# A change to a kernel

A Trainium2 kernel in raw Bass. Each change is traced through the code before it is run; then its result is given, and at the end why.

## The inputs

From the reference program:

~~~python
D_MODEL = 1024
BATCH = 1
SEQ = 512
DEPTH = 1
GRID_W = 64
NA_HEADS = 8
NA_HEAD_DIM = 64
NA_WIDTH = NA_HEADS * NA_HEAD_DIM
WIN_H_MAX = 8
WIN_W = 16
GLA_HEADS = 4
GLA_DK = 64
GLA_DV = 128
GLA_KEY_WIDTH = GLA_HEADS * GLA_DK
GLA_VAL_WIDTH = GLA_HEADS * GLA_DV
GLA_GATE_RANK = 16
GLA_GATE_NORMALIZER = 16.0
GLA_CHUNK = 64
MIX_WIDTH = NA_WIDTH + GLA_VAL_WIDTH
IN_SIZES = (NA_WIDTH, NA_WIDTH, NA_WIDTH, GLA_KEY_WIDTH, GLA_KEY_WIDTH, GLA_VAL_WIDTH, GLA_VAL_WIDTH, GLA_GATE_RANK, GLA_GATE_RANK)
IN_PROJ_WIDTH = sum(IN_SIZES)
N_GROUPS = 4
EXPERTS_PER_GROUP = 8
N_EXPERTS = N_GROUPS * EXPERTS_PER_GROUP
TOP_K_IN_GROUP = 2
D_FF_EXPERT = 512
RMS_EPS = 1e-6
kernel_name = 'hybrid_na_gla_hiermoe_encoder'
_drawn_inputs = setup_inputs
def setup_inputs(seed: int = 0) -> dict:
    key = jax.random.key(seed)
    ks = jax.random.split(key, 20)
    nrm = lambda k, shape, scale: jax.random.normal(k, shape, jnp.float32) * scale
    L = DEPTH
    return {
        'x': nrm(ks[0], (BATCH, SEQ, D_MODEL), 1.0),
        'norm_mix_g': 1.0 + nrm(ks[1], (L, D_MODEL), 0.01),
        'w_in': nrm(ks[2], (L, D_MODEL, IN_PROJ_WIDTH), D_MODEL ** -0.5),
        'w_g2_f': nrm(ks[3], (L, GLA_GATE_RANK, GLA_KEY_WIDTH), GLA_GATE_RANK ** -0.5),
        'b_g_f': nrm(ks[4], (L, GLA_KEY_WIDTH), 0.1),
        'w_g2_b': nrm(ks[5], (L, GLA_GATE_RANK, GLA_KEY_WIDTH), GLA_GATE_RANK ** -0.5),
        'b_g_b': nrm(ks[6], (L, GLA_KEY_WIDTH), 0.1),
        'gla_norm_g': 1.0 + nrm(ks[7], (L, GLA_DV), 0.01),
        'rpb': nrm(ks[8], (L, NA_HEADS, 2 * WIN_H_MAX - 1, 2 * WIN_W - 1), 0.02),
        'w_out': nrm(ks[9], (L, MIX_WIDTH, D_MODEL), MIX_WIDTH ** -0.5),
        'norm_ffn_g': 1.0 + nrm(ks[10], (L, D_MODEL), 0.01),
        'w_grp': nrm(ks[11], (L, D_MODEL, N_GROUPS), D_MODEL ** -0.5),
        'b_grp': nrm(ks[12], (L, N_GROUPS), 0.01),
        'w_exp': nrm(ks[13], (L, D_MODEL, N_EXPERTS), D_MODEL ** -0.5),
        'b_exp': nrm(ks[14], (L, N_EXPERTS), 0.01),
        'w_gate': nrm(ks[15], (L, N_EXPERTS, D_MODEL, D_FF_EXPERT), D_MODEL ** -0.5),
        'w_up': nrm(ks[16], (L, N_EXPERTS, D_MODEL, D_FF_EXPERT), D_MODEL ** -0.5),
        'w_down': nrm(ks[17], (L, N_EXPERTS, D_FF_EXPERT, D_MODEL), D_FF_EXPERT ** -0.5),
        'final_norm_g': 1.0 + nrm(ks[18], (D_MODEL,), 0.01),
    }
def setup_inputs(seed=0):
    import zlib
    import numpy as np
    out = dict(_drawn_inputs(seed))
    spreads = {}
    factors = {'norm_mix_g': 2.865,
     'b_g_f': 2.755,
     'gla_norm_g': 6.659,
     'rpb': 8.0,
     'norm_ffn_g': 3.817,
     'b_grp': 5.223,
     'b_exp': 5.499,
     'final_norm_g': 5.814}
    for name, (base, spread) in spreads.items():
        noise = np.random.default_rng([zlib.crc32(name.encode()), seed]).standard_normal(out[name].shape)
        drawn = base * np.exp(spread * noise) if base else spread * noise
        out[name] = __import__('jax').numpy.asarray(drawn.astype(out[name].dtype))
    for name, factor in factors.items():
        out[name] = (out[name] * factor).astype(out[name].dtype)
    return out
~~~

## The kernel

This version passes the check below. Parts that the changes do not touch are left out, as marked.

~~~python
from contextlib import ExitStack
import concourse.bass as bass
from concourse import mybir
ALU = mybir.AluOpType
ACT = mybir.ActivationFunctionType
AX = mybir.AxisListType
F32 = mybir.dt.float32
BF16 = mybir.dt.bfloat16
U32 = mybir.dt.uint32
I32 = mybir.dt.int32
P = 128
D = 1024
T = 512
TT = T // P
KC = D // P
GRID_W = 64
ROWS = T // GRID_W
WIN_W = 16
NA_HEADS, NA_DIM = 8, 64
PAIRS = NA_HEADS // 2
BLK_W = P // ROWS
BLOCKS = GRID_W // BLK_W
KEY_W = 2 * BLK_W
NKEY = KEY_W * ROWS
KEY_START = [min(max(b * BLK_W - WIN_W // 2, 0), GRID_W - KEY_W) for b in range(BLOCKS)]
BIAS_VAR = [0, 1, 1, 2]
RPB_H, RPB_W = 2 * ROWS - 1, 2 * WIN_W - 1
RPB_RUN = RPB_W * (ROWS - 1) + KEY_W + WIN_W
RPB_PAD = WIN_W
GLA_HEADS, DK, DV = 4, 64, 128
CHUNK = 64
NCH = T // CHUNK
HP = GLA_HEADS // 2
RANK = 16
GROUPS, PER_GROUP = 4, 8
EXPERTS = GROUPS * PER_GROUP
FF = 512
FC = FF // P
SLOTS = 64
RING = 3
UNITS = 10
SETS = 4
LAST = EXPERTS - 1
PIECES = 4
EPS = 1e-6
NEG = -1e30
LOWEST = -3e38
UNIT_BANKS = 2
GV_UNITS = range(5, 9)
GR_FIRST = range(9, 9 + UNIT_BANKS)
V_BANKS = [6, 7, 0, 1]
GLA_BANK = [0] * 6 + [2, 3]
POOL_TILES = 2
Y_BANK = [7, 1]
IN_NQ, IN_NK, IN_NV, IN_GQK, IN_GV, IN_GR, IN_LR = 0, 512, 1024, 1536, 2048, 2560, 3072
def unit_bank(n):
    return 2 + n - GV_UNITS[0] if n in GV_UNITS else n % UNIT_BANKS
def ff_chunk(k):
    return slice(256 * (k // 2) + k % 2, 256 * (k // 2) + 256, 2)
def words(kib):
    return int(kib * 256)
def mixer_and_moe(nc, x, rpb, w_in, w_g2, b_g, gla_g, g_mix, w_out, g_ffn, g_ffn_T, w_r, b_r, w_gate, w_up, w_down, g_fin,
                  c_small, c_mask, c_scan, c_tok, out, limit=SLOTS):
    with ExitStack() as ctx:
        arena = ctx.enter_context(nc.sbuf_tensor("arena", [P, words(219)], F32))
        pbank = [ctx.enter_context(nc.psum_tensor(f"bank{i}", [P, 512], F32)) for i in range(8)]
        upper_b = ctx.enter_context(nc.sbuf_tensor("upper_b", [P, P], BF16))
        ones_b = ctx.enter_context(nc.sbuf_tensor("ones_b", [P, P], BF16))
        both_b = ctx.enter_context(nc.sbuf_tensor("both_b", [P, TT, EXPERTS], BF16))
        y_tok = nc.dram_tensor("y_tok", [2 * T * 2, D // 2], F32).ap()
        def sem(name):
            return ctx.enter_context(nc.semaphore(name))
        def at(kib, *shape):
            n = 1
            for s in shape:
                n *= s
            v = arena[:, words(kib):words(kib) + n]
            if len(shape) == 2:
                return v.rearrange("p (a b) -> p a b", b=shape[1])
            if len(shape) == 3:
                return v.rearrange("p (a b c) -> p a b c", b=shape[1], c=shape[2])
            return v
        hT = at(0, KC, T)
        w_buf = [at(16, KC, 512), at(32, KC, 512)]
        bias = at(48, NA_HEADS, 3, NKEY)
        na_v = at(72, 2 * BLOCKS - 1, 512)
# ... lines 87 to 92 left out
        xs = at(102, TT, D)
        gb = at(102, 4, T)
        k_rows = at(102, 4, TT, P)
        q_rel = at(110, 4, T)
        rpb_run = at(118, NA_HEADS, RPB_RUN)
        k_rel = at(118, 4, T)
        o_junk = at(118, 16, DV)
        vT = at(110, PAIRS, T)
        k_dec = at(126, 4, T)
        o_rows = at(126, TT, 512)
        w_og = [at(102, KC // 4, D), at(179, KC // 4, D)]
        w_on = at(112, KC // 2, D)
        q_exp = at(134, 4, T)
        scan_keep = at(140, T)
# ... lines 107 to 130 left out
        def take(n):
            v = small[:, pos[0]:pos[0] + n]
            pos[0] += n
            return v
        ident, upper, causal, iota = take(128), take(128), take(64), take(SLOTS)
# ... lines 136 to 149 left out
        def rtake(*shape):
            n = 1
            for s in shape:
                n *= s
            v = rt[:, rpos[0]:rpos[0] + n]
            rpos[0] += n
            assert rpos[0] <= 768
            if len(shape) == 2:
                v = v.rearrange("p (a b) -> p a b", b=shape[1])
            return v
# ... lines 160 to 176 left out
        def gate_unit(e):
            return at(unit_kib[3 * e % UNITS], KC, FF)
        def up_unit(e):
            return at(unit_kib[(3 * e + 1) % UNITS], KC, FF)
        def wrapped(e):
            return 3 * e % UNITS == UNITS - 1
        def gate_and_up(e, k, cols):
            gate = gate_unit(e)[:, k, cols]
            step = words(unit_kib[(3 * e + 1) % UNITS] - unit_kib[3 * e % UNITS])
            return bass.AP(gate.tensor, gate.offset, [gate.ap[0], [step, 2], gate.ap[-1]])
        def down_unit(e):
            return at(unit_kib[(3 * e + 2) % UNITS], FC, D)
# ... lines 189 to 218 left out
        xT_done, hT_act, hT_vec = sem("xT_done"), sem("hT_act"), sem("hT_vec")
        unit_done, unit_evicted = sem("unit_done"), sem("unit_evicted")
        gates_done, z_done, abs_done, expa_done = sem("gates_done"), sem("z_done"), sem("abs_done"), sem("expa_done")
        softp_done, g_done, scan_done, d1_done = sem("softp_done"), sem("g_done"), sem("scan_done"), sem("d1_done")
        e12_done, q_rel_done, k_rel_done, d3_done = sem("e12_done"), sem("q_rel_done"), sem("k_rel_done"), sem("d3_done")
        e3_done, dec_done, e4_done = sem("e3_done"), sem("dec_done"), sem("e4_done")
        k_dec_done, q_exp_done = sem("k_dec_done"), sem("q_exp_done")
        r_step, rg_done, bias_done = sem("r_step"), sem("rg_done"), sem("bias_done")
        kT_done, k_rows_done, scores_done = sem("kT_done"), sem("k_rows_done"), sem("scores_done")
        st_zero, sb_copied, st_done = sem("st_zero"), sem("sb_copied"), sem("st_done")
        state_done, state_used = sem("state_done"), sem("state_used")
        o_done, oss_done, oms_done, oroot_done = sem("o_done"), sem("oss_done"), sem("oms_done"), sem("oroot_done")
        orstd_done, y_done, yg_done, yg_evicted = sem("orstd_done"), sem("y_done"), sem("yg_done"), sem("yg_evicted")
        v_done, v_act, v_vec = sem("v_done"), sem("v_act"), sem("v_vec")
        s_done, s_added, nmax_done = sem("s_done"), sem("s_added"), sem("nmax_done")
        exp_done, rsum_done, p_scaled = sem("exp_done"), sem("rsum_done"), sem("p_scaled")
        pT_done, pT_evicted, pv_done, yn_evicted = sem("pT_done"), sem("pT_evicted"), sem("pv_done"), sem("yn_evicted")
        wout_in, g2_in, gf_in = sem("wout_in"), sem("g2_in"), sem("gf_in")
        wo_done, x1_done = sem("wo_done"), sem("x1_done")
        xr_done, res_pool = sem("xr_done"), sem("res_pool")
# ... lines 239 to 268 left out
        def x1_by_chunk(t):
            return x1[:, t].rearrange("p (q k) -> p k q", k=KC)
# ... lines 271 to 273 left out
        groups = [("lr", None, IN_LR), ("gqk", 0, IN_GQK), ("gv", 1, IN_GV), ("gr", 0, IN_GR),
                  ("nq", 1, IN_NQ), ("nk", 0, IN_NK), ("nv", 1, IN_NV)]
        @block.sync
        def _(sp):
# ... lines 278 to 285 left out
            for g in (1, 2):
                sp.dma_start(w_buf[groups[g][1]], win_d[:, :, groups[g][2]:groups[g][2] + 512]).then_inc(win_in[g], 16)
            for h in range(NA_HEADS):
                run = bass.AP(rpb.tensor, h * RPB_H * RPB_W, [[1, BLK_W], [RPB_W, ROWS], [1, RPB_RUN]])
                sp.dma_start(rpb_run[:, h], run).then_inc(bias_in, 16)
            sp.dma_start(mask.rearrange("p a b -> p (a b)"), c_mask).then_inc(bias_in, 16)
            sp.dma_start(scan_keep, c_scan).then_inc(late_in, 16)
            sp.dma_start(gla_gb, gla_g.broadcast_to((P, DV))).then_inc(late_in, 16)
            sp.dma_start(b_r_sb, b_r.broadcast_to((P, GROUPS + EXPERTS))).then_inc(late_in, 16)
            sp.dma_start(tok_c, c_tok).then_inc(late_in, 16)
            for g in range(3, 7):
                sp.wait_ge(unit_done, 1 + 4 * (g - 2))
                sp.dma_start(w_buf[groups[g][1]], win_d[:, :, groups[g][2]:groups[g][2] + 512]).then_inc(win_in[g], 16)
            sp.wait_ge(state_done, NCH - 1)
            sp.dma_start(w_og[0], wout_d[:, KC // 2:3 * KC // 4]).then_inc(wog_in, 16)
# ... lines 301 to 306 left out
            def flat(w):
                return w.rearrange("p k f -> p (k f)")
            def load_g(e):
                sp.dma_start(flat(gate_unit(e)), flat(wg_d[e])).then_inc(wg_in[e % SETS], 16)
            def load_u(e):
                sp.dma_start(flat(up_unit(e)), flat(wu_d[e])).then_inc(wu_in[e % SETS], 16)
            def load_d(e):
                sp.dma_start(down_unit(e).rearrange("p (h c) d -> p h (c d)", h=2), wd_d[e]).then_inc(wd_in[e % SETS], 16)
            sp.wait_ge(unit_done, 25)
            load_g(0)
            load_u(0)
            load_d(0)
            sp.wait_ge(yg_done, GLA_HEADS)
            sp.wait_ge(v_done, 2 * BLOCKS - 1)
            sp.dma_start(w_on, wout_d[:, 0:KC // 2]).then_inc(wout_in, 16)
            sp.wait_ge(pv_done, 4 * PAIRS)
            sp.wait_ge(og_done, 2 * TT)
            load_g(1)
            load_u(1)
            load_d(1)
# ... lines 327 to 333 left out
            for part in range(2):
                sp.wait_ge(gu_done if part else gu_half_done, 1)
                sp.dma_start(up_unit(3)[:, halves[part]], wu_d[3][:, halves[part]]).then_inc(wu_in[3], 16)
            load_d(3)
# ... lines 338 to 354 left out
            for k in range(2):
                for s in range(RING):
                    sp.wait_ge(y_stored[s], 16 * len(range(s, EXPERTS - 1 + k, RING)))
                for t in range(TT):
                    sp.dma_start(got[k][:, t], y_tok_d[k, t]).then_inc(later_in[t] if k else sooner_in, 16)
            sp.wait_ge(most_done, 1)
            general = sp.value_load(most[0:1, 0:1], min_val=0, max_val=T)
# ... lines 362 to 379 left out
        def _(pe):
# ... lines 381 to 387 left out
            count = [0]
            def unit(lhs, rhs):
                n = count[0]
                if n in GV_UNITS:
                    pe.wait_ge(z_done, n - GV_UNITS[0] + 1)
                elif n in GR_FIRST:
                    pe.wait_ge(unit_evicted, n - len(GV_UNITS) - UNIT_BANKS + 1)
                elif n >= UNIT_BANKS:
                    pe.wait_ge(unit_evicted, n - UNIT_BANKS + 1)
                for k in range(KC):
                    m = pe.matmul(pbank[unit_bank(n)][:], lhs(k), rhs(k), start=(k == 0), stop=(k == KC - 1))
                m.then_inc(unit_done, 1)
                count[0] += 1
            def weights_stationary(g, m):
                w = w_buf[groups[g][1]]
                unit(lambda k: w[:, k, m * P:(m + 1) * P], lambda k: hT[:, k])
            def tokens_stationary(g, t):
                w = w_buf[groups[g][1]]
                unit(lambda k: hT[:, k, t * P:(t + 1) * P], lambda k: w[:, k])
            pe.wait_ge(win_in[0], 16)
            for k in range(KC):
                j = 32 * (k % 4)
                pe.wait_ge(hT_act if k % 2 else hT_vec, k // 2 + 1)
                m = pe.matmul(pbank[0][j:j + 32], w_lr[:, k], hT[:, k], start=(k < 4), stop=(k >= 4))
            m.then_inc(unit_done, 1)
            count[0] += 1
            pe.wait_ge(win_in[1], 16)
            weights_stationary(1, 0)
            pe.wait_ge(unit_evicted, 1)
            pe.wait_ge(consts_in, 48)
            for m in range(4):
# ... lines 419 to 435 left out
            def scores(d):
                for j in range(NCH // 2):
                    for hp in range(HP):
                        for n in (2 * j, 2 * j + 1):
                            for par in range(2):
                                rows = slice(64 * par, 64 * par + 64)
                                c = (hp * (NCH // 2) + j) * CHUNK
                                mm = pe.matmul(pbank[2 + 2 * d + par][64 * (n % 2):64 * (n % 2) + 64, c:c + CHUNK],
                                               k_rel[rows, 2 * d + hp, n * CHUNK:(n + 1) * CHUNK],
                                               q_rel[rows, 2 * d + hp, n * CHUNK:(n + 1) * CHUNK], start=True, stop=True)
                mm.then_inc(scores_done, 1)
            for d in range(2):
                scores(d)
# ... lines 449 to 475 left out
            def o_bank(t, par):
                return pbank[2 + 2 * par + t // 2]
            def o_cols(t, hp):
                return slice((t % 2) * 256 + hp * DV, (t % 2) * 256 + (hp + 1) * DV)
# ... lines 480 to 500 left out
            NU = PAIRS * BLOCKS
            def na_scores(i):
                pair, b = divmod(i, BLOCKS)
                if i >= 2:
                    pe.wait_ge(s_added, 2 * (i - 1))
                for par in range(2):
                    rows = slice(64 * par, 64 * par + 64)
                    k0 = KEY_START[b] * ROWS
                    mm = pe.matmul(pbank[2 + 2 * (i % 2) + par][:, 0:NKEY], na_q[rows, pair, b * P:(b + 1) * P],
                                   na_k[rows, pair, k0:k0 + NKEY], start=True, stop=True)
                mm.then_inc(s_done, 1)
            pe.wait_ge(win_in[6], 16)
            for m in range(2):
                weights_stationary(6, m)
            pe.wait_ge(y_done, 16)
            pe.wait_ge(unit_evicted, 21)
            na_scores(0)
            na_scores(1)
            for h in range(GLA_HEADS):
                if h >= 2:
                    pe.wait_ge(yg_evicted, h - 1)
                for t in range(TT):
                    mm = pe.transpose(pbank[6 + h % 2][:, t * P:(t + 1) * P], o_rows[:, t, h * DV:(h + 1) * DV], ident)
                mm.then_inc(yg_done, 1)
            for m in range(2, 4):
                weights_stationary(6, m)
            na_scores(2)
            na_scores(3)
            pe.wait_ge(unit_evicted, 25)
            pe.wait_ge(yg_evicted, GLA_HEADS)
            for i in range(2 * BLOCKS - 1):
                if i >= 4:
                    pe.wait_ge(v_vec if i % 2 else v_act, i // 2 - 1)
                for m in range(PAIRS):
                    mm = pe.transpose(pbank[V_BANKS[i % 4]][:, m * P:(m + 1) * P], vT[:, m, i * 64:i * 64 + P], ident)
                mm.then_inc(v_done, 1)
            pe.wait_ge(v_act, BLOCKS - 1)
            def gla_share(n):
                j, part = divmod(n, 2)
                if n == 0:
                    pe.wait_ge(wog_in, 32)
                if part == 0:
                    if GLA_BANK[j]:
                        pe.wait_ge(s_added, 2 * (NU - 1))
                    elif j >= 1:
                        pe.wait_ge(og_added, j)
                t, half = divmod(j, 2)
                for k in (2 * part, 2 * part + 1):
                    mm = pe.matmul(pbank[GLA_BANK[j]][:], yT[:, KC // 2 + k, t * P:(t + 1) * P],
                                   w_og[part][:, k % 2, half * 512:(half + 1) * 512], start=(k == 0), stop=(k == KC // 2 - 1))
                if part == 1:
                    mm.then_inc(og_done, 1)
            for i in range(2, NU + 4):
# ... lines 554 to 566 left out
                                              probs[u % 4][:, par, c * P:(c + 1) * P], ident)
                    mm.then_inc(pT_done, 1)
                if 0 <= i - 3 < NU:
                    u = i - 3
                    pair, b = divmod(u, BLOCKS)
                    pe.wait_ge(pT_evicted, u + 1)
                    if u == 0:
                        pe.wait_ge(v_act, BLOCKS)
                        pe.wait_ge(v_vec, BLOCKS - 1)
                    if b == 0 and pair >= 2:
                        pe.wait_ge(yn_evicted, pair - 1)
                    v0 = KEY_START[b] * ROWS // 64
                    for c in range(2):
                        for par in range(2):
                            h = 2 * pair + par
# ... lines 582 to 587 left out
            def out_proj(t, half):
                if t >= 2:
                    pe.wait_ge(x1_done, 2 * (t - 2) + half + 1)
                for k in range(KC // 2):
                    mm = pe.matmul(pbank[2 * (t % 2) + half][:], yT[:, k, t * P:(t + 1) * P],
                                   w_on[:, k, half * 512:(half + 1) * 512], start=(k == 0), stop=(k == KC // 2 - 1))
                mm.then_inc(wo_done, 1)
            def x1_T(t):
                pe.wait_ge(x1_done, 2 * (t + 1))
                if t >= 1:
                    pe.wait_ge(h2T_act, t)
                    pe.wait_ge(h2T_vec, t)
                for k in range(KC):
                    mm = pe.transpose(pbank[4 + k // 4][:, (k % 4) * P:(k % 4 + 1) * P], x1[:, t, k * P:(k + 1) * P], ident)
                mm.then_inc(h2T_done, 1)
            def router(t):
                pe.wait_ge(h2T_act, t + 1)
                pe.wait_ge(h2T_vec, t + 1)
                if t >= 2:
                    pe.wait_ge(lg_evicted, t - 1)
                for k in range(KC):
                    mm = pe.matmul(pbank[6 + t % 2][:, 0:GROUPS + EXPERTS], hT2[t % 2][:, k], wr_sb[:, k],
                                   start=(k == 0), stop=(k == KC - 1))
                mm.then_inc(lg_done, 1)
            pe.wait_ge(yn_evicted, PAIRS)
            pe.wait_ge(wout_in, 16)
            pe.wait_ge(og_added, 6)
            def keep_clock(n):
                for _ in range(n):
                    pe.matmul(pbank[1][:, 0:P], ident, ident, start=True, stop=True)
# ... lines 618 to 644 left out
            def pick_rows(e, t0, t1):
                if t0 == 0:
                    pe.wait_ge(picked, e + 1)
                for t in range(t0, t1):
                    for k in range(KC):
                        for i in range(3):
                            mm = pe.matmul(pbank[3][:, k * SLOTS:(k + 1) * SLOTS], h2_part[t][i][:, k], pick[e % RING][:, t],
                                           start=(t == 0 and k == 0 and i == 0), stop=(t == TT - 1 and k == KC - 1 and i == 2))
                if t1 == TT:
                    mm.then_inc(xt_done, 1)
# ... lines 655 to 673 left out
            def hidden_T(e):
                pe.wait_ge(hid_done, e + 1)
                pe.nop(nofuse=True)
                for cc in range(2):
                    mm = pe.transpose(pbank[4][:, cc * P:(cc + 1) * P], hid[e % RING][:, cc:256:2], ident)
                mm.then_inc(ht_done, 1)
            def down(e):
                pe.wait_ge(ht_evicted, e + 1)
                if e < LAST:
                    pe.wait_ge(wd_in[e % SETS], 16 * (e // SETS) + 16)
                for kc in range(FC):
                    if e == LAST and kc % 2 == 0:
                        pe.wait_ge(last_d_in[kc // 2], 16)
                    for half in range(2):
                        mm = pe.matmul(pbank[5 + e % RING][64 * half:64 * half + 64, :], hidT[:, kc % 2, kc // 2],
                                       down_unit(e)[:, kc, half * 512:(half + 1) * 512],
                                       start=(kc == 0), stop=(kc == FC - 1))
                mm.then_inc(d_done, 1)
            def destinations():
                pe.wait_ge(rows_split, 1)
                for k in range(2):
                    for t in range(TT):
                        for half in range(2):
                            mm = pe.matmul(pbank[7][64 * half:64 * half + 64, 0:2 * EXPERTS], by_slot[k][:, t],
                                           by_expert[k][:, t].rearrange("p a e -> p (a e)"),
                                           start=(k == 0 and t == 0), stop=(k == 1 and t == TT - 1))
                mm.then_inc(rows_summed, 1)
# ... lines 701 to 750 left out
        def _(act):
            def scaled_copy(dst, src, scale):
                return nc.scalar.activation(dst, src, ACT.Identity, scale=scale)
# ... lines 754 to 759 left out
            for k in range(1, KC, 2):
                act.wait_ge(xT_done, k + 1)
                scaled_copy(hT[:, k], pbank[k][:], gmix[:, k:k + 1]).then_inc(hT_act, 1)
            def gla_q_evict(n, m):
                act.wait_ge(unit_done, n + 1)
                dst = gq[:, m] if m < HP else gk[:, m - HP]
                scaled_copy(dst, pbank[n % 2][:], DK ** -0.5 if m < HP else 1.0).then_inc(unit_evicted, 1)
            def gv_evict(n, t):
                act.wait_ge(unit_done, n + 1)
                nc.scalar.copy(gv[:, t], pbank[unit_bank(n)][:]).then_inc(unit_evicted, 1)
            act.wait_ge(sumsq_done, TT)
            act.wait_ge(unit_done, 1)
            nc.scalar.copy(lr, pbank[0][:]).then_inc(unit_evicted, 1)
            gla_q_evict(1, 0)
            for m in range(4):
# ... lines 775 to 800 left out
            for t in range(TT):
                act.wait_ge(unit_done, 10 + t)
                nc.scalar.copy(rg[:, t], pbank[(9 + t) % 2][:])
                nc.scalar.activation(r_exp[:, t], pbank[(9 + t) % 2][:], ACT.Exp, scale=-1.0).then_inc(unit_evicted, 1)
            act.wait_ge(dec_done, 2)
            act.wait_ge(e4_done, 1)
            for m in range(4):
                act.wait_ge(kT_done, m + 1)
                nc.scalar.copy(k_rows[:, m].rearrange("p t j -> p (t j)"), pbank[6 + m % 2][:]).then_inc(k_rows_done, 1)
            act.wait_ge(scores_done, 2)
            act.wait_ge(st_zero, 1)
            for par in range(2):
# ... lines 813 to 816 left out
            for m in range(4):
                act.wait_ge(unit_done, 14 + m)
                nc.scalar.activation(na_q[:, m].rearrange("p (w r) -> p w r", r=ROWS),
                                     pbank[(13 + m) % 2][:].rearrange("p (r w) -> p w r", w=GRID_W),
                                     ACT.Identity, scale=NA_DIM ** -0.5).then_inc(unit_evicted, 1)
            act.wait_ge(k_dec_done, 1)
            for m in range(4):
                act.wait_ge(unit_done, 18 + m)
                nc.scalar.copy(na_k[:, m].rearrange("p (w r) -> p w r", r=ROWS),
                               pbank[(17 + m) % 2][:].rearrange("p (r w) -> p w r", w=GRID_W)).then_inc(unit_evicted, 1)
            def o_slice(t, h):
                hp, par = divmod(h, 2)
                c0 = (t % 2) * 256 + hp * DV
                return pbank[2 + 2 * par + t // 2][:, c0:c0 + DV]
            for t in range(TT):
                act.wait_ge(o_done, t // 2 * 2 + 2)
                for h in range(GLA_HEADS):
                    nc.scalar.activation(o_junk[:, 4 * t + h], o_slice(t, h), ACT.Square,
                                         accum_out=oss[:, t, h:h + 1]).then_inc(oss_done, 1)
            act.wait_ge(oms_done, 1)
            nc.scalar.activation(oroot, oss, ACT.Sqrt).then_inc(oroot_done, 1)
            def vT_evict(m):
                act.wait_ge(unit_done, 22 + m)
                nc.scalar.copy(vT[:, m].rearrange("p (w r) -> p w r", r=ROWS),
                               pbank[(21 + m) % 2][:].rearrange("p (r w) -> p w r", w=GRID_W)).then_inc(unit_evicted, 1)
            def na_exp(i):
                act.wait_ge(nmax_done, i + 1)
                for par in range(2):
                    nc.scalar.activation(probs[i % 4][:, par], probs[i % 4][:, par], ACT.Exp, bias=nmax[:, i, par:par + 1],
                                         accum_out=psum_[:, i, par:par + 1]).then_inc(exp_done, 1)
            vT_evict(0)
            vT_evict(1)
            for h in range(GLA_HEADS):
                act.wait_ge(yg_done, h + 1)
                nc.scalar.copy(yT[:, 4 + h], pbank[6 + h % 2][:]).then_inc(yg_evicted, 1)
            na_exp(0)
            na_exp(1)
            vT_evict(2)
            vT_evict(3)
            act.wait_ge(rg_done, TT)
            for i in range(0, 2 * BLOCKS - 1, 2):
                act.wait_ge(v_done, i + 1)
                nc.scalar.copy(na_v[:, i], pbank[V_BANKS[i % 4]][:]).then_inc(v_act, 1)
            NU = PAIRS * BLOCKS
            for i in range(2, NU + 4):
                if i - 2 < NU:
                    u = i - 2
                    act.wait_ge(pT_done, u + 1)
                    if u >= 2:
                        act.wait_ge(pv_done, u - 1)
                    nc.scalar.copy(probsT[u % 2].rearrange("p a b -> p (a b)"), pbank[6][:]).then_inc(pT_evicted, 1)
                if i < NU:
                    na_exp(i)
                if i >= 4 and (i - 4) % BLOCKS == BLOCKS - 1:
                    pair = (i - 4) // BLOCKS
                    act.wait_ge(pv_done, i - 3)
                    nc.scalar.copy(yT[:, pair].rearrange("p (r w) -> p w r", w=GRID_W),
                                   pbank[Y_BANK[pair % 2]][:].rearrange("p (w r) -> p w r", r=ROWS)).then_inc(yn_evicted, 1)
            def square(t):
                act.wait_ge(x1_done, 2 * (t + 1))
                nc.scalar.activation(junk2[t], x1[:, t], ACT.Square, accum_out=ssq2[:, t:t + 1]).then_inc(sumsq_done, 1)
            def square_root(t):
                act.wait_ge(ms_done, TT + t + 1)
                nc.scalar.activation(root2[:, t:t + 1], ssq2[:, t:t + 1], ACT.Sqrt).then_inc(root_done, 1)
            def x1_T_evict(t):
                act.wait_ge(h2T_done, t + 1)
                if t >= 2:
                    act.wait_ge(lg_done, t - 1)
                nc.scalar.copy(hT2[t % 2][:, 0:4].rearrange("p a b -> p (a b)"), pbank[4][:]).then_inc(h2T_act, 1)
            def hi(t, ks):
                act.wait_ge(sumsq_done, TT + t + 1)
                act.wait_ge(rstd_done, TT + t + 1)
                nc.scalar.activation(h2_part[t][0][:, ks], x1_by_chunk(t)[:, ks], ACT.Identity,
                                     scale=rstd2[:, t:t + 1]).then_inc(hi_done, 1)
            def mid(t, ks, rests):
                act.wait_ge(rest_done, rests)
                nc.scalar.copy(h2_part[t][1][:, ks], rest2[t % 2][:, ks]).then_inc(mid_done, 1)
            square(0)
            square_root(0)
# ... lines 896 to 919 left out
            def silu(e):
                act.wait_ge(gu_done, e + 1)
                nc.scalar.activation(hid[e % RING], pbank[e % RING][:, 0:256], ACT.Silu).then_inc(sil_done, 1)
            def hidden_T_evict(e):
                act.wait_ge(ht_done, e + 1)
                nc.scalar.copy(hidT.rearrange("p c h t -> p (c h t)"), pbank[4][:, 0:256]).then_inc(ht_evicted, 1)
            for e in range(EXPERTS):
                silu(e)
# ... lines 928 to 954 left out
        def _(dve):
            def tt(out_, a, b, op):
                return nc.vector.tensor_tensor(out_, a, b, op)
# ... lines 958 to 980 left out
            def spread(v, d, i):
                return v[:, d * half:(d + 1) * half, i:i + 1].broadcast_to((P, half, CHUNK))
# ... lines 983 to 986 left out
            def per_dir(v):
                return v.rearrange("p (d m) t -> p d (m t)", d=2)
            def same_dirs(v):
                return v.rearrange("p m t -> p (m t)").unsqueeze(1).broadcast_to((P, 2, HP * T))
            dve.wait_ge(e12_done, 1)
            dve.wait_ge(unit_evicted, 3)
            dve.wait_ge(xT_done, KC)
            tt(per_dir(q_rel), per_dir(gE), same_dirs(gq), ALU.mult).then_inc(q_rel_done, 1)
# ... lines 995 to 1000 left out
            for t in range(TT):
                dve.wait_ge(unit_evicted, 10 + t)
                nc.vector.tensor_scalar(r_exp[:, t], r_exp[:, t], 1.0, None, ALU.add).then_inc(r_step, 1)
                dve.wait_ge(r_step, 3 * t + 1)
# ... lines 1005 to 1009 left out
                rv = rg[:, t].rearrange("p (h v) -> p h v", v=DV)
                tt(rv, rv, gain, ALU.mult).then_inc(rg_done, 1)
            dve.wait_ge(sb_copied, 4)
            for par in range(2):
                for c in range(2):
                    cm = causal[64 * c:64 * c + 64].bitcast(U32).unsqueeze(1).broadcast_to((64, 8, CHUNK))
                    nc.vector.copy_predicated(st[64 * c:64 * c + 64, par * 8:par * 8 + 8, 64 * c:64 * c + 64], cm,
                                              pbank[2 + par][64 * c:64 * c + 64, :].rearrange("p (a i) -> p a i", i=CHUNK)
                                              ).then_inc(st_done, 1)
            dve.wait_ge(rg_done, TT)
            for s in range(NCH - 1):
                dve.wait_ge(state_done, min(s // 2 * 2 + 2, NCH - 1))
# ... lines 1022 to 1033 left out
            dve.wait_ge(oss_done, 16)
            nc.vector.tensor_scalar(oss, oss, 1.0 / DV, EPS, ALU.mult, ALU.add).then_inc(oms_done, 1)
            dve.wait_ge(oroot_done, 1)
            nc.vector.reciprocal(orstd, oroot).then_inc(orstd_done, 1)
            dve.wait_ge(orstd_done, 1)
            for t in range(TT):
                for h in range(GLA_HEADS):
                    hp, par = divmod(h, 2)
                    c0 = (t % 2) * 256 + hp * DV
                    nc.vector.scalar_tensor_tensor(o_rows[:, t, h * DV:(h + 1) * DV],
                                                   pbank[2 + 2 * par + t // 2][:, c0:c0 + DV], orstd[:, t, h:h + 1],
                                                   rg[:, t, h * DV:(h + 1) * DV], ALU.mult, ALU.mult).then_inc(y_done, 1)
            NU = PAIRS * BLOCKS
            nc.vector.tensor_copy(upper_b[:], upper).then_inc(router_ready, 1)
            nc.vector.memset(ones_b[:], 1.0).then_inc(router_ready, 1)
            dve.wait_ge(g2_in, 48)
            tt(wr_sb, wr_sb, gffn.unsqueeze(2).broadcast_to((P, KC, GROUPS + EXPERTS)), ALU.mult).then_inc(router_ready, 1)
            dve.wait_ge(bias_done, 3 * NA_HEADS)
            for i in range(NU + 5):
                if i == 2:
                    for v in range(1, 2 * BLOCKS - 1, 2):
                        dve.wait_ge(v_done, v + 1)
                        nc.vector.tensor_copy(na_v[:, v], pbank[V_BANKS[v % 4]][:]).then_inc(v_vec, 1)
                if i % 2 == 0 and i >= 6:
                    j = i // 2 - 3
                    dve.wait_ge(og_done, j + 1)
                    xv = x1[:, j // 2, (j % 2) * 512:(j % 2 + 1) * 512]
                    tt(xv, xv, pbank[GLA_BANK[j]][:], ALU.add).then_inc(og_added, 1)
                if i < NU:
# ... lines 1063 to 1078 left out
            def then(ins):
                n_step[0] += 1
                ins.then_inc(route_step, 1)
                dve.wait_ge(route_step, n_step[0])
# ... lines 1083 to 1125 left out
            def residual(t):
                for half in range(2):
                    dve.wait_ge(wo_done, 2 * t + half + 1)
                    xv = x1[:, t, half * 512:(half + 1) * 512]
                    tt(xv, xv, pbank[2 * (t % 2) + half][:], ALU.add).then_inc(x1_done, 1)
            def norm2(t):
                dve.wait_ge(sumsq_done, TT + t + 1)
                nc.vector.tensor_scalar(ssq2[:, t:t + 1], ssq2[:, t:t + 1], 1.0 / D, EPS, ALU.mult, ALU.add).then_inc(ms_done, 1)
                dve.wait_ge(root_done, TT + t + 1)
                nc.vector.reciprocal(rstd2[:, t:t + 1], root2[:, t:t + 1]).then_inc(rstd_done, 1)
            def x1_T_evict(t):
                dve.wait_ge(h2T_done, t + 1)
                if t >= 2:
                    dve.wait_ge(lg_done, t - 1)
                nc.vector.tensor_copy(hT2[t % 2][:, 4:8].rearrange("p a b -> p (a b)"), pbank[5][:]).then_inc(h2T_vec, 1)
            def rest(t, ks, his):
                dve.wait_ge(rstd_done, TT + t + 1)
                dve.wait_ge(hi_done, his)
                if t >= 2:
                    dve.wait_ge(parts_done, t - 1)
                nc.vector.scalar_tensor_tensor(rest2[t % 2][:, ks], x1_by_chunk(t)[:, ks], rstd2[:, t:t + 1],
                                               h2_part[t][0][:, ks], ALU.mult, ALU.subtract).then_inc(rest_done, 1)
# ... lines 1148 to 1170 left out
            def pick_slots(e):
                nc.vector.tensor_tensor(pick[e % RING], iota.unsqueeze(1).broadcast_to((P, TT, SLOTS)),
                                        code[:, :, e:e + 1].broadcast_to((P, TT, SLOTS)), ALU.is_equal).then_inc(picked, 1)
# ... lines 1174 to 1202 left out
            def rows_T_evict(e):
                dve.wait_ge(xt_done, e + 1)
                tt(xT, pbank[3][:].rearrange("p (k t) -> p k t", k=KC), gffn_pk.unsqueeze(2).broadcast_to((P, KC, SLOTS)),
                   ALU.mult).then_inc(xt_evicted, 1)
            def hidden(e):
                dve.wait_ge(sil_done, e + 1)
                tt(hid[e % RING], pbank[e % RING][:, 256:512], hid[e % RING], ALU.mult).then_inc(hid_done, 1)
            def y_evict(e):
                dve.wait_ge(d_done, e + 1)
                if e >= RING:
                    dve.wait_ge(y_stored[e % RING], 16 * (e // RING))
                nc.vector.tensor_copy(y_sb[e % RING], pbank[5 + e % RING][:]).then_inc(y_evicted, 1)
# ... lines 1215 to 1218 left out
            def join_destinations():
                dve.wait_ge(rows_summed, 1)
                nc.vector.scalar_tensor_tensor(tab_f, pbank[7][:, 0:EXPERTS], 256.0, half_col.broadcast_to((P, EXPERTS)),
                                               ALU.mult, ALU.add).then_inc(rows_joined, 1)
                dve.wait_ge(rows_joined, 1)
                tt(tab_f, tab_f, pbank[7][:, EXPERTS:2 * EXPERTS], ALU.add).then_inc(rows_joined, 1)
                dve.wait_ge(rows_joined, 2)
                nc.vector.tensor_copy(tab_u, tab_f).then_inc(dest_done, 1)
# ... lines 1227 to 1235 left out
            def final_norm(t):
                dve.wait_ge(sumsq_done, 2 * TT + t + 1)
                nc.vector.tensor_scalar(ssq3[:, t:t + 1], ssq3[:, t:t + 1], 1.0 / D, EPS, ALU.mult, ALU.add).then_inc(ms_done, 1)
                dve.wait_ge(root_done, 2 * TT + t + 1)
                nc.vector.reciprocal(rstd3[:, t:t + 1], root3[:, t:t + 1]).then_inc(rstd_done, 1)
                dve.wait_ge(rstd_done, 2 * TT + t + 1)
                if t >= POOL_TILES:
                    nc.vector.scalar_tensor_tensor(res[:, t], x2[:, t], rstd3[:, t:t + 1], gfb, ALU.mult,
                                                   ALU.mult).then_inc(res_done, 1)
# ... lines 1245 to 1247 left out
            with dve.If(general > limit):
                nc.vector.tensor_copy(ident_b, ident).then_inc(a_col, 1)
                dve.wait_ge(d_done, EXPERTS)
                for t in range(TT):
# ... lines 1252 to 1289 left out
        def _(pool):
            pool.wait_ge(bias_in, 16 * NA_HEADS + 16)
            for h in range(NA_HEADS):
                for v in range(3):
# ... lines 1294 to 1296 left out
                    nc.gpsimd.tensor_tensor(bias[:, h, v].rearrange("p (j r) -> p j r", r=ROWS), run,
                                            mask[:, v].rearrange("p (j r) -> p j r", r=ROWS), ALU.add).then_inc(bias_done, 1)
            pool.wait_ge(bias_done, 3 * NA_HEADS)
            pool.wait_ge(e12_done, 2)
            pool.wait_ge(unit_evicted, 5)
            def per_dir(v):
                return v.rearrange("p (d m) t -> p d (m t)", d=2)
            keys = gk.rearrange("p m t -> p (m t)").unsqueeze(1).broadcast_to((P, 2, HP * T))
            nc.gpsimd.tensor_tensor(per_dir(k_rel), per_dir(gz), keys, ALU.mult).then_inc(k_rel_done, 1)
            pool.wait_ge(e3_done, 1)
            nc.gpsimd.tensor_tensor(per_dir(k_dec), per_dir(gE), keys, ALU.mult).then_inc(k_dec_done, 1)
            pool.wait_ge(q_exp_done, 1)
            pool.wait_ge(k_dec_done, 1)
            nc.gpsimd.memset(st, 0.0).then_inc(st_zero, 1)
            for t in range(TT - 1):
                pool.wait_ge(mid_done, t + 1)
                nc.gpsimd.tensor_tensor(h2_part[t][2], rest2[t % 2], h2_part[t][1], ALU.subtract).then_inc(parts_done, 1)
            for h in range(2):
                pool.wait_ge(mid_done, TT + h)
                nc.gpsimd.tensor_tensor(h2_part[TT - 1][2][:, halves[h]], rest2[(TT - 1) % 2][:, halves[h]],
                                        h2_part[TT - 1][1][:, halves[h]], ALU.subtract).then_inc(parts_done, 1)
            last_row = EXPERTS * SLOTS - 1
            pool.wait_ge(dest_done, 1)
            for e in range(EXPERTS):
                pool.wait_ge(y_evicted, e + 1)
                nc.gpsimd.indirect_dma_start(y_tok, bass.IndirectOffsetOnAxis(ap=tab_u[:, e:e + 1], axis=0), y_sb[e % RING], None,
                                             bounds_check=last_row, oob_is_err=False).then_inc(y_stored[e % RING], 16)
            pool.wait_ge(gf_in, 16)
            for t in range(POOL_TILES):
                pool.wait_ge(xr_done, t + 1)
                nc.gpsimd.tensor_tensor(res[:, t], junk3[:, t], gfb, ALU.mult).then_inc(res_pool, 1)
def constants():
    import numpy as np
# ... lines 1330 to 1349 left out
def kernel(**inputs):
# ... lines 1351 to 1359 left out
    ins = {
# ... lines 1361 to 1363 left out
        "w_g2": np.tile(w_g2, (4, 1)),
# ... lines 1365 to 1377 left out
    for name, v in ins.items():
        v = np.ascontiguousarray(v)
        arrays["in_" + name] = v
        args.append(nc.dram_tensor("in_" + name, v.shape, mybir.dt.from_np(v.dtype), kind="ExternalInput").ap())
    args.append(nc.dram_tensor("out0", (1, T, D), F32, kind="ExternalOutput").ap())
# ... lines 1383 to 1385 left out
~~~

## The check

Each version is built for the chip and then run in the instruction-level simulator with its race detector on. The run must end, and the outputs must be finite and agree with the reference within bounds. A version can fail by a data race, a semaphore race, a deadlock, NaN or inf, wrong values, a read of memory that it has not written, or a refusal by the build. The simulator fills memory that was never written with NaN and refuses most reads of bytes that still belong to an earlier tile. The race detector takes semaphore waits and drains, with what follows from them, as order. Queue order serves between TensorE's matmuls and transposes, except in the row-tile case below; on another engine it does not order a compute instruction's write after an earlier compute instruction's read, whatever the distance. It also counts as data races, when nothing orders them, two engines on one PSUM bank and 32-partition quadrant, reads included; two matmuls from different row tiles of one tiling mode into one bank and quadrant; and two Pool instructions in which different Q7 cores both read or both write the same 16 partitions, the cores being counted from each operand's start partition. A wait on an engine's compute instruction covers its earlier compute instructions. Most reads of SBUF or PSUM bytes last written under another tensor's name are refused, padding included.

## Change 1, to the kernel above

~~~diff
--- before.py
+++ after.py
@@ -48,7 +48,6 @@
 UNIT_BANKS = 2
 GV_UNITS = range(5, 9)
 GR_FIRST = range(9, 9 + UNIT_BANKS)
-V_BANKS = [6, 7, 0, 1]
 GLA_BANK = [0] * 6 + [2, 3]
 POOL_TILES = 2
 Y_BANK = [7, 1]
@@ -96,8 +95,8 @@
         q_rel = at(110, 4, T)
         rpb_run = at(118, NA_HEADS, RPB_RUN)
         k_rel = at(118, 4, T)
-        o_junk = at(118, 16, DV)
-        vT = at(110, PAIRS, T)
+        o_junk = at(126, 16, DV)
+        hT_cols = at(110, KC, T)
         k_dec = at(126, 4, T)
         o_rows = at(126, TT, 512)
         w_og = [at(102, KC // 4, D), at(179, KC // 4, D)]
@@ -224,12 +223,13 @@
         e3_done, dec_done, e4_done = sem("e3_done"), sem("dec_done"), sem("e4_done")
         k_dec_done, q_exp_done = sem("k_dec_done"), sem("q_exp_done")
         r_step, rg_done, bias_done = sem("r_step"), sem("rg_done"), sem("bias_done")
+        cols_done = sem("cols_done")
         kT_done, k_rows_done, scores_done = sem("kT_done"), sem("k_rows_done"), sem("scores_done")
         st_zero, sb_copied, st_done = sem("st_zero"), sem("sb_copied"), sem("st_done")
         state_done, state_used = sem("state_done"), sem("state_used")
         o_done, oss_done, oms_done, oroot_done = sem("o_done"), sem("oss_done"), sem("oms_done"), sem("oroot_done")
         orstd_done, y_done, yg_done, yg_evicted = sem("orstd_done"), sem("y_done"), sem("yg_done"), sem("yg_evicted")
-        v_done, v_act, v_vec = sem("v_done"), sem("v_act"), sem("v_vec")
+        v_vec = sem("v_vec")
         s_done, s_added, nmax_done = sem("s_done"), sem("s_added"), sem("nmax_done")
         exp_done, rsum_done, p_scaled = sem("exp_done"), sem("rsum_done"), sem("p_scaled")
         pT_done, pT_evicted, pv_done, yn_evicted = sem("pT_done"), sem("pT_evicted"), sem("pv_done"), sem("yn_evicted")
@@ -317,7 +317,6 @@
             load_u(0)
             load_d(0)
             sp.wait_ge(yg_done, GLA_HEADS)
-            sp.wait_ge(v_done, 2 * BLOCKS - 1)
             sp.dma_start(w_on, wout_d[:, 0:KC // 2]).then_inc(wout_in, 16)
             sp.wait_ge(pv_done, 4 * PAIRS)
             sp.wait_ge(og_done, 2 * TT)
@@ -404,6 +403,11 @@
             def tokens_stationary(g, t):
                 w = w_buf[groups[g][1]]
                 unit(lambda k: hT[:, k, t * P:(t + 1) * P], lambda k: w[:, k])
+            def columns_stationary(g, b):
+                w = w_buf[groups[g][1]]
+                if b >= UNIT_BANKS:
+                    pe.wait_ge(v_vec, 2 * (b - UNIT_BANKS) + 1)
+                unit(lambda k: hT_cols[:, k, b * P:(b + 1) * P], lambda k: w[:, k])
             pe.wait_ge(win_in[0], 16)
             for k in range(KC):
                 j = 32 * (k % 4)
@@ -510,8 +514,9 @@
                                    na_k[rows, pair, k0:k0 + NKEY], start=True, stop=True)
                 mm.then_inc(s_done, 1)
             pe.wait_ge(win_in[6], 16)
-            for m in range(2):
-                weights_stationary(6, m)
+            pe.wait_ge(cols_done, KC)
+            for b in range(2):
+                columns_stationary(6, b)
             pe.wait_ge(y_done, 16)
             pe.wait_ge(unit_evicted, 21)
             na_scores(0)
@@ -522,23 +527,17 @@
                 for t in range(TT):
                     mm = pe.transpose(pbank[6 + h % 2][:, t * P:(t + 1) * P], o_rows[:, t, h * DV:(h + 1) * DV], ident)
                 mm.then_inc(yg_done, 1)
-            for m in range(2, 4):
-                weights_stationary(6, m)
+            for b in range(2, 4):
+                columns_stationary(6, b)
             na_scores(2)
             na_scores(3)
             pe.wait_ge(unit_evicted, 25)
             pe.wait_ge(yg_evicted, GLA_HEADS)
-            for i in range(2 * BLOCKS - 1):
-                if i >= 4:
-                    pe.wait_ge(v_vec if i % 2 else v_act, i // 2 - 1)
-                for m in range(PAIRS):
-                    mm = pe.transpose(pbank[V_BANKS[i % 4]][:, m * P:(m + 1) * P], vT[:, m, i * 64:i * 64 + P], ident)
-                mm.then_inc(v_done, 1)
-            pe.wait_ge(v_act, BLOCKS - 1)
             def gla_share(n):
                 j, part = divmod(n, 2)
                 if n == 0:
                     pe.wait_ge(wog_in, 32)
+                    pe.wait_ge(v_vec, 2 * BLOCKS - 2)
                 if part == 0:
                     if GLA_BANK[j]:
                         pe.wait_ge(s_added, 2 * (NU - 1))
@@ -570,9 +569,6 @@
                     u = i - 3
                     pair, b = divmod(u, BLOCKS)
                     pe.wait_ge(pT_evicted, u + 1)
-                    if u == 0:
-                        pe.wait_ge(v_act, BLOCKS)
-                        pe.wait_ge(v_vec, BLOCKS - 1)
                     if b == 0 and pair >= 2:
                         pe.wait_ge(yn_evicted, pair - 1)
                     v0 = KEY_START[b] * ROWS // 64
@@ -835,28 +831,24 @@
                                          accum_out=oss[:, t, h:h + 1]).then_inc(oss_done, 1)
             act.wait_ge(oms_done, 1)
             nc.scalar.activation(oroot, oss, ACT.Sqrt).then_inc(oroot_done, 1)
-            def vT_evict(m):
-                act.wait_ge(unit_done, 22 + m)
-                nc.scalar.copy(vT[:, m].rearrange("p (w r) -> p w r", r=ROWS),
-                               pbank[(21 + m) % 2][:].rearrange("p (r w) -> p w r", w=GRID_W)).then_inc(unit_evicted, 1)
+            def v_evict(b):
+                act.wait_ge(unit_done, 22 + b)
+                nc.scalar.copy(na_v[:, 2 * b], pbank[(21 + b) % 2][:]).then_inc(unit_evicted, 1)
             def na_exp(i):
                 act.wait_ge(nmax_done, i + 1)
                 for par in range(2):
                     nc.scalar.activation(probs[i % 4][:, par], probs[i % 4][:, par], ACT.Exp, bias=nmax[:, i, par:par + 1],
                                          accum_out=psum_[:, i, par:par + 1]).then_inc(exp_done, 1)
-            vT_evict(0)
-            vT_evict(1)
+            act.wait_ge(rg_done, TT)
+            v_evict(0)
+            v_evict(1)
             for h in range(GLA_HEADS):
                 act.wait_ge(yg_done, h + 1)
                 nc.scalar.copy(yT[:, 4 + h], pbank[6 + h % 2][:]).then_inc(yg_evicted, 1)
             na_exp(0)
             na_exp(1)
-            vT_evict(2)
-            vT_evict(3)
-            act.wait_ge(rg_done, TT)
-            for i in range(0, 2 * BLOCKS - 1, 2):
-                act.wait_ge(v_done, i + 1)
-                nc.scalar.copy(na_v[:, i], pbank[V_BANKS[i % 4]][:]).then_inc(v_act, 1)
+            v_evict(2)
+            v_evict(3)
             NU = PAIRS * BLOCKS
             for i in range(2, NU + 4):
                 if i - 2 < NU:
@@ -1043,6 +1035,15 @@
                     nc.vector.scalar_tensor_tensor(o_rows[:, t, h * DV:(h + 1) * DV],
                                                    pbank[2 + 2 * par + t // 2][:, c0:c0 + DV], orstd[:, t, h:h + 1],
                                                    rg[:, t, h * DV:(h + 1) * DV], ALU.mult, ALU.mult).then_inc(y_done, 1)
+            def v_between(b):
+                dve.wait_ge(unit_done, 22 + b)
+                v = pbank[(21 + b) % 2]
+                if b > 0:
+                    nc.vector.tensor_copy(na_v[64:128, 2 * b - 1], v[0:64, :]).then_inc(v_vec, 1)
+                if b < BLOCKS - 1:
+                    nc.vector.tensor_copy(na_v[0:64, 2 * b + 1], v[64:128, :]).then_inc(v_vec, 1)
+            v_between(0)
+            v_between(1)
             NU = PAIRS * BLOCKS
             nc.vector.tensor_copy(upper_b[:], upper).then_inc(router_ready, 1)
             nc.vector.memset(ones_b[:], 1.0).then_inc(router_ready, 1)
@@ -1051,9 +1052,8 @@
             dve.wait_ge(bias_done, 3 * NA_HEADS)
             for i in range(NU + 5):
                 if i == 2:
-                    for v in range(1, 2 * BLOCKS - 1, 2):
-                        dve.wait_ge(v_done, v + 1)
-                        nc.vector.tensor_copy(na_v[:, v], pbank[V_BANKS[v % 4]][:]).then_inc(v_vec, 1)
+                    v_between(2)
+                    v_between(3)
                 if i % 2 == 0 and i >= 6:
                     j = i // 2 - 3
                     dve.wait_ge(og_done, j + 1)
@@ -1308,6 +1308,12 @@
             pool.wait_ge(q_exp_done, 1)
             pool.wait_ge(k_dec_done, 1)
             nc.gpsimd.memset(st, 0.0).then_inc(st_zero, 1)
+            pool.wait_ge(scores_done, 2)
+            pool.wait_ge(hT_act, KC // 2)
+            pool.wait_ge(hT_vec, KC // 2)
+            for k in range(KC):
+                nc.gpsimd.tensor_copy(hT_cols[:, k].rearrange("p (w r) -> p w r", r=ROWS),
+                                      hT[:, k].rearrange("p (r w) -> p w r", w=GRID_W)).then_inc(cols_done, 1)
             for t in range(TT - 1):
                 pool.wait_ge(mid_done, t + 1)
                 nc.gpsimd.tensor_tensor(h2_part[t][2], rest2[t % 2], h2_part[t][1], ALU.subtract).then_inc(parts_done, 1)
~~~

### Trace

1. Hunks in order.
- `V_BANKS` is removed.
- `o_junk` moves from 118 to 126 KiB. `vT` is replaced by `hT_cols = at(110, KC, T)`, 16 KiB, 110 to 126.
- `cols_done` is added. `v_done` and `v_act` are removed, and `v_vec` stays.
- SP drops `sp.wait_ge(v_done, 2 * BLOCKS - 1)` before the `w_on` load (112 to 128 KiB).
- PE gains `columns_stationary`, with a `v_vec` wait for b ≥ 2.
- PE waits `cols_done` 8 and runs units 21 and 22 by columns.
- PE runs units 23 and 24 by columns. The V transposes go, and `gla_share(0)` waits `v_vec` 6.
- PE drops the `v_act` and `v_vec` waits at u == 0.
- ACT gains `v_evict(b)`, copying `pbank[(21 + b) % 2]` into `na_v[:, 2 * b]`. The `rg_done` wait moves up.
- DVE gains `v_between(b)`, copying halves of the same bank into the odd slots of `na_v`.
- DVE calls `v_between(2)` and `v_between(3)` at i == 2.
- Pool copies `hT` into `hT_cols` in column order, 8 increments of `cols_done`.

2. Constants: ROWS = 8, BLK_W = 16, BLOCKS = 4. Unit numbers are 0 for lr, 1–4 gqk, 5–8 gv, 9–12 gr, 13–16 nq, 17–20 nk and 21–24 nv. Unit n raises `unit_done` to n + 1, which agrees with `22 + b` for n = 21 + b. `unit_bank(21 + b)` gives banks 1, 0, 1, 0, which agrees with `(21 + b) % 2`.

3. Values and legality. `hT_cols[:, k]` is written as `p (w r)` from `hT` read as `p (r w)`, so block b holds columns 16b to 16b+15 for all 8 rows.
- The matmul output is 128 tokens by 512 features, the layout that the old transpose of `vT[:, m, i*64:i*64+P]` produced for i = 2b.
- Odd slot 2b+1 needs tokens 128b+64 to 128b+191. `v_between(b)` writes its partitions 0:64 from `v[64:128]`, and `v_between(b+1)` writes its partitions 64:128 from `v[0:64]`. Slots 1, 3 and 5 are each filled completely.
- The Pool copy has both operands in SBUF starting at partition 0, so each Q7 core stays on its own 16 partitions.
- The DVE copies have one PSUM input, fp32, 64 partitions starting at 0 or 64, with the output shifted by 64. Whether the build accepts this shift, the Trainium skill does not say.

4. The readers of bank 1 after unit 21 (b = 0).
- ACT runs `act.wait_ge(rg_done, TT)`, `act.wait_ge(unit_done, 22)`, then `nc.scalar.copy(na_v[:, 0], pbank[1][:])`, reading all four quadrants.
- DVE runs `dve.wait_ge(unit_done, 22)`, then `tensor_copy(na_v[0:64, 1], v[64:128, :])`, reading quadrants 2 and 3 of bank 1.

Does a wait order one read after the other?

5. First direction: DVE after ACT.
- `v_evict(0)` raises `unit_evicted` to 22. `v_between` waits only on `unit_done`.
- The DVE waits before it are `oss_done` 16, `oroot_done` 1 and `orstd_done` 1. The ACT `Sqrt` that raises `oroot_done` stands before `v_evict(0)` in the ACT stream, so it covers nothing later.
- `unit_done` 22 comes from unit 21. Its wait is `unit_evicted` at 21 − 2 + 1 = 20, the third `na_k` eviction, again before `v_evict(0)`.

The DVE read has no path from the ACT copy.

6. Second direction: ACT after DVE.
- ACT has waited on `oms_done` 1 and `rg_done` 4, both raised by DVE instructions before the `y_done` loop.
- `unit_done` 22 follows `cols_done` 8 and `win_in[6]`. PE waits `y_done` 16 only after unit 22, and even that count is raised before `v_between(0)`.
- No ACT line waits on `v_vec`.

The two reads are therefore unordered. The Trainium skill's "PSUM — Partial Sum Buffer" states that ScalarE and VectorE on one bank and quadrant collide even when both only read, and the check counts this as a data race.

7. The other trips.
- b = 1, bank 0: both engines wait `unit_done` 23 only. ACT reads all quadrants, and DVE reads `v[0:64]` and `v[64:128]`. Unit 22 waits `unit_evicted` 21, before `v_evict(0)`, so this pair is unordered as well.
- b = 2, bank 1: `unit_done` 24 follows `unit_evicted` 22 and `v_vec` 1, which cover the readers of b = 0 only. ACT's last DVE wait is `nmax_done` 2, from trip i = 1, before `v_between(2)`. This pair stays open too.
- b = 3, bank 0: `unit_done` 25 follows `unit_evicted` 23 and `v_vec` 3, the readers of b = 1. DVE reads `v[0:64]` beside `v_evict(3)` with nothing between them.

In the old code the even and odd values of i used different entries of `V_BANKS`, so the two engines never shared a bank for one transpose group.

8. PE reuse of the banks. `v_vec` counts 1 after b = 0, 3 after b = 1, 5 after b = 2 and 6 after b = 3. Unit 23 waits 2·0 + 1 = 1 and unit 24 waits 2·1 + 1 = 3, each covering the DVE reads of the bank it overwrites. `gla_share(0)` writes bank 0 after `unit_evicted` 25 and `v_vec` 6. These waits match the counts.

9. Deadlock? `v_between(0)` needs unit 21, which needs `cols_done` 8. Pool needs `scores_done` 2, `hT_act` and `hT_vec`, all earlier than unit 21. `v_between(2)` needs unit 23, which follows the `yg` transposes and `v_vec` 1, and `v_between(3)` needs `v_vec` 3, raised before the loop. `na_scores(2)` waits `s_added` 2 from DVE trips before i == 2. The printed lines form no cycle.

10. `hT_cols` over 110–126 KiB.
- It replaces `q_rel` and `k_rel`, read by `scores`, and `pool.wait_ge(scores_done, 2)` covers those reads. `rpb_run` was read by Pool before `bias_done` 24, which Pool waits on.
- `xs` spans 102–118, and DVE wrote `q_rel` after `xT_done` 8.
- Other readers of this range could stand in the lines left out.

11. `o_junk` at 126–134 overlays `k_dec` and `o_rows`. ACT waits `k_dec_done` and `o_done` before it. DVE writes `o_rows` after `oss_done` 16, which orders it after the junk writes. The last readers of `k_dec` are in lines left out.

12. The removed SP wait.
- `w_on` covers 112–128 KiB and overwrites `hT_cols`, which units 23 and 24 read.
- The printed wait `yg_done` 4 is raised before those units.
- The earlier `sp.wait_ge(unit_done, 25)` covers unit 24, which closes the write after those reads.
- The `o_rows` part at 126–128 is covered by `yg_done` 4.

13. The removed waits at u == 0. The even slots are covered by `pe.wait_ge(unit_evicted, 25)`. The odd slots depend on `gla_share(0)` running before the first PV matmul that reads them, and that call site is left out.

14. Weighing. The unordered ACT and DVE reads of bank 1, quadrants 2 and 3, follow from printed lines and are missing their order on every schedule. The same gap repeats for b = 1, 2 and 3. The partition-shifted copy and the unseen lines in steps 10, 11 and 13 are only possible faults. The forecast is a data race, a PSUM bank conflict between `v_evict(0)` and `v_between(0)`.

Verdict before the run: it fails with a data race (chance of passing: 3 in 100).

### Result

The version failed with a data race.

~~~text
PsumBankConflict: PSUM bank conflict (core 0): Activation READ(bank1) and the earlier DVE READ(bank1) both use PSUM bank 1, partitions 64-95, and nothing orders them: the earlier instruction is DVE instruction #94 and engine Activation is only synchronized with DVE instructions through #76.
Prior Instruction I-6514 : DVE TensorCopy wait:S[unit_done]>=22 out=[dt.float32@arena_set+18944:[[56064, 64], [1, 512]]] in=[dt.float32@bank1_set+32768:[[512, 64], [1, 512]]]  update:S[v_vec]++1
Current Instruction I-5940 : ACT TensorCopy wait:S[unit_done]>=22 out=[dt.float32@arena_set+18432:[[56064, 128], [1, 512]]] in=[dt.float32@bank1_set:[[512, 128], [1, 512]]]  update:S[unit_evicted]++1
~~~

## Trying a fix

Steps 4 to 6 found this fault: DVE #94 is `v_between(0)` copying `v[64:128]`, the Activation copy is `v_evict(0)`, both behind `unit_done` 22. Step 7 repeats it for three blocks. `v_between` must wait on `unit_evicted`. Step 13's dropped odd-slot wait returns, since the call site of `gla_share(0)` is left out.

~~~diff
--- before.py
+++ after.py
@@ -570,4 +570,6 @@
                     pair, b = divmod(u, BLOCKS)
                     pe.wait_ge(pT_evicted, u + 1)
+                    if u == 0:
+                        pe.wait_ge(v_vec, 2 * BLOCKS - 2)
                     if b == 0 and pair >= 2:
                         pe.wait_ge(yn_evicted, pair - 1)
@@ -1037,5 +1039,5 @@
                                                    rg[:, t, h * DV:(h + 1) * DV], ALU.mult, ALU.mult).then_inc(y_done, 1)
             def v_between(b):
-                dve.wait_ge(unit_done, 22 + b)
+                dve.wait_ge(unit_evicted, 22 + b)
                 v = pbank[(21 + b) % 2]
                 if b > 0:
~~~

`v_evict(b)` raises `unit_evicted` to 22 + b, so each DVE read follows the ACT read of its bank. For b = 2 and 3 ACT first needs `nmax_done` 2, raised by trip 1 according to step 7, before `v_between(2)`; no printed cycle appears. `v_vec` reaches 6, so the PE wait ends. The main risk is an early write to `na_v` over bytes whose readers are left out. A pass is likely. Chance of passing: 77 in 100.

The patched version passed the check.

The pass confirms the order that was missing: each DVE read now follows the ACT copy of its bank, which cures the fault, though the patched version was not run on a chip. The wait at `u == 0` rests on a guess at the left-out call site of `gla_share(0)`. No run tested it alone, so it may be more order than needed.

## Why change 1 failed

The rule that two engines on one bank and quadrant collide, reads included, stands in the check and in the Trainium skill's "PSUM — Partial Sum Buffer". That page reports `PSUM_COLLISION` and mostly wrong data for colliding readers, so on a chip the copies could read wrong data when they overlap (not run). Before the change, `V_BANKS` gave ACT banks 6 and 0 and DVE banks 7 and 1.

The trace in hindsight. The forecast was right, and steps 4 to 6 decided it. The repeats in step 7 did not get a run of their own, since the failing run stopped at the first pair; the patched version orders them with the same wait. The doubt in step 3 is settled for the build, which accepted the partition-shifted PSUM copy; that copy was not run on a chip. Steps 10, 11 and 13 rested on left-out lines. The patched version keeps the layouts of steps 10 and 11 and drew no report. For step 13 it adds a `v_vec` wait at `u == 0`, so whether the failing version had that gap stays open.

To carry over. When a change brings a second engine to a PSUM bank and quadrant, check that its accesses are ordered against the other engine's, reads included, directly or through other waits. A shared wait on the producer orders both after the producer, but not against each other. One engine can evacuate the bank, and the other can wait on that evacuation before it reads.
